# A change to a kernel

A Trainium2 kernel in raw Bass. Each change is traced through the code before it is run; then its result is given, and at the end why.

## The inputs

From the reference program:

~~~python
D_MODEL = 1024
BATCH = 1
SEQ = 512
DEPTH = 1
HEAD_DIM = 64
RET_HEADS = 8
DSA_HEADS = 8
RET_WIDTH = RET_HEADS * HEAD_DIM
DSA_WIDTH = DSA_HEADS * HEAD_DIM
MIX_WIDTH = RET_WIDTH + DSA_WIDTH
IDX_HEADS = 8
IDX_DIM = 64
TOPK_MAX = 256
RET_CHUNK = 128
Q_BLOCK = 128
D_FF = 2816
CONV_WIDTH = 3
ROPE_THETA = 10000.0
EPS = 1e-6
IN_SIZES = (RET_WIDTH, RET_WIDTH, RET_WIDTH, RET_WIDTH,
            DSA_WIDTH, HEAD_DIM, HEAD_DIM,
            IDX_HEADS * IDX_DIM, IDX_DIM, IDX_HEADS)
IN_WIDTH = 4 * RET_WIDTH + DSA_WIDTH + 2 * HEAD_DIM + IDX_HEADS * IDX_DIM + IDX_DIM + IDX_HEADS
DEPTH_2 = 2
N_A_LAYERS = DEPTH_2 // 2
N_B_LAYERS = DEPTH_2 - N_A_LAYERS
HGRN_EXPAND = 128
HGRN_HEADS = D_MODEL // HGRN_EXPAND
HGRN_DK = HGRN_EXPAND
HGRN_DV = D_MODEL // HGRN_HEADS
HGRN_D_KEY = HGRN_HEADS * HGRN_DK
HGRN_D_VAL = HGRN_HEADS * HGRN_DV
HGRN_CHUNK = 64
NSA_HEADS = 16
NSA_KV_HEADS = 4
NSA_GROUP = NSA_HEADS // NSA_KV_HEADS
N_BRANCH = 3
CMP_BLOCK = 32
def setup_inputs(seed=0):
    out = dict(first_inputs(seed))
    for name, value in second_inputs(seed + 1).items():
        if name != "x":
            out[name + "_2"] = value
    return out
def setup_inputs(seed=0):
    import zlib
    import numpy as np
    out = dict(_drawn_inputs(seed))
    spreads = {}
    factors = {'mix_norm_post': 3.308,
     'ffn_norm_pre': 3.174,
     'ffn_norm_post': 4.669,
     'conv_b': 6.691,
     'ada_b_2': 3.399,
     'norm_mix_2': 8.0,
     'norm_ffn_2': 8.0,
     'hgrn_out_norm_2': 8.0,
     'kv_ada_b_2': 8.0,
     'kv_norm_2': 27.059,
     'nsa_k_norm_2': 25.988,
     'cmp_pos_2': 30.129,
     'nsa_q_norm_2': 27.963}
    for name, (base, spread) in spreads.items():
        noise = np.random.default_rng([zlib.crc32(name.encode()), seed]).standard_normal(out[name].shape)
        drawn = base * np.exp(spread * noise) if base else spread * noise
        out[name] = __import__('jax').numpy.asarray(drawn.astype(out[name].dtype))
    for name, factor in factors.items():
        out[name] = (out[name] * factor).astype(out[name].dtype)
    return out
~~~

## The kernel

This version passes the check below. Parts that the changes do not touch are left out, as marked.

~~~python
from contextlib import ExitStack
import numpy as np
import concourse.bass as bass
from concourse import mybir
F32 = mybir.dt.float32
F32R = mybir.dt.float32r
I8 = mybir.dt.int8
ALU = mybir.AluOpType
ACT = mybir.ActivationFunctionType
AX = mybir.AxisListType.X
P = 128
S = 512
NT = S // P
D = 1024
KT = D // P
HD = 64
RH = 8
# ... lines 18 to 22 left out
REPLACED = -3e38
SCALE = HD ** -0.5
# ... lines 25 to 28 left out
NCMP = 31
# ... lines 30 to 37 left out
def shape_constants():
    f = np.float32
    inv = (f(10000.0) ** (-np.arange(0, HD, 2, dtype=f) / f(HD))).astype(f)
    ang = np.arange(S, dtype=f)[:, None] * inv[None, :]
    tok = lambda a: np.ascontiguousarray(a.reshape(NT, P, -1).transpose(1, 0, 2))
    rope = np.stack([tok(np.cos(ang)), tok(np.sin(ang)), tok(-np.sin(ang))], axis=1).astype(f)
    p = np.arange(P)
    j = np.arange(S)
    log_g = np.log(1.0 - 2.0 ** (-5.0 - np.arange(RH)))
    within = np.exp(log_g[None, :] * p[:, None])
    pair_head = np.where(p[:, None] < HD, 0, 1) + 2 * np.arange(RH // 2)[None, :]
    same = (p[:, None] < HD) == (p[None, :] < HD)
# ... lines 50 to 61 left out
    small = np.concatenate([np.eye(P), rope.reshape(P, -1), strip, cmp_bias.reshape(P, -1), (t >= 31) * 1.0], axis=1)
    return {"c_small": small.astype(f), "c_ret": ret.astype(f),
            "c_masks": np.stack(masks, 1).astype(f)}
def build(nc, io, out):
    ctx = ExitStack()
    with ctx:
# ... lines 68 to 99 left out
        qk_norm = sb("qk_norm", [P, 3, HD])
        cmp_norm = sb("cmp_norm", [P, HD])
        stat = sb("stat", [P, 256])
# ... lines 103 to 108 left out
        best = sb("best", [P, 3, 8])
        ident = small[:, 0:128]
        rope_t = small[:, 128:512].rearrange("p (k t d) -> p k t d", k=3, t=NT)
        strip = small[:, 512:1024]
        cmp_bias = small[:, 1024:1148].rearrange("p (t c) -> p t c", t=NT)
        row_valid = small[:, 1148:1152]
        def carve(sizes):
            at, got = 0, []
            for n in sizes:
                got.append(arena[:, at:at + n])
                at += n
            assert at <= 28160, at
            return got
        bank_full = [sem(f"bank_full{b}") for b in range(8)]
# ... lines 123 to 129 stand in the diff
            tables_done whole_done hi_done lo_done piece_done x_split hid_hi acc_done gate_row_in0 gate_row_in1
            acc_half zero_done keys_zero k_shifted rk_shifted x0_hi x0_split kv_staged x4_hi x4_split out_hi cmp_zero x_ready_v""".split()
        s = {n: sem(n) for n in names}
        bank_use, bank_fills, bank_frees, turn = {}, [0] * 8, [0] * 8, [0]
        def plan_bank(key, bank=None, counted=True):
            if bank is None:
                bank = turn[0]
                turn[0] = (bank + 1) % 8
            assert key not in bank_use, key
            bank_use[key] = (bank, bank_fills[bank], bank_frees[bank])
            bank_fills[bank] += counted
            bank_frees[bank] += 1
        FULL, FREE = bank_full, bank_free
# ... lines 143 to 147 left out
        def filled(eng, key):
            b, fill, _ = bank_use[key]
            eng.wait_ge(FULL[b], fill + 1)
            return ps[:, b]
        def full(key):
            return FULL[bank_use[key][0]]
        def free(key):
            return FREE[bank_use[key][0]]
        def evacuated(eng, key):
            b, _, f = bank_use[key]
            eng.wait_ge(FREE[b], f + 1)
        def own_order(eng, own):
            count = [0]
            def step(ins):
                ins.then_inc(own, 1)
                count[0] += 1
            def after(but=0):
                if count[0] > but:
                    eng.wait_ge(own, count[0] - but)
# ... lines 167 to 191 left out
        P1 = {"iq": [(2688, 512)], "kk": [(2560, 128), (3200, 72)], "aq": [(2048, 512)], "rk": [(512, 512)],
              "rq": [(0, 512)], "rv": [(1024, 512)], "rg": [(1536, 512)]}
        P1_ORDER = ["iq", "kk", "rv", "rk", "rq", "aq", "rg"]
        ROPED = ["iq", "kk", "rk", "rq", "aq"]
        INDEX_UNIT = P1_ORDER.index("rk")
# ... lines 197 to 208 left out
        ADA_N = {mj: n for n, mj in enumerate(ADA)}
# ... lines 210 to 235 left out
        def plan_ffn(i, w_up, w_down):
# ... lines 237 to 251 left out
            for g, (k0, n) in enumerate(down_groups):
# ... lines 253 to 262 left out
        def plan_out(name, w, n_in=KT):
            for kt in range(n_in):
                plan_bank((name, "T", kt))
# ... lines 266 to 273 left out
        def t_key(name, i, n):
            return (name, "T", i - i % 2 if copied_together(n) else i)
        def plan_attention(name, n_units, width):
            for i in range(n_units):
                plan_bank((name, "S", i), i % 2)
                if copied_together(width(i)):
                    if i % 2 == 0:
                        plan_bank((name, "T", i), 2 + i // 2 % 2)
                else:
                    plan_bank((name, "T", i), 2 + i % 2)
# ... lines 284 to 287 left out
        P1_PIECES = [(k, q) for k in range(len(P1_ORDER)) for q in range(4)]
        for k, name in enumerate(P1_ORDER):
# ... lines 290 to 298 left out
            if k and P1_ORDER[k - 1] in ROPED:
                for t in range(NT):
                    plan_bank((P1_ORDER[k - 1], "T", t), 4 * ((k - 1) % 2) + t)
            if k == INDEX_UNIT:
                for t in range(1, NT):
                    for h in range(RH):
                        plan_bank(("index", t, h), h % 4)
            plan_split_unit(name, together(*loads), (name, NT - 1))
        def p1_piece(w, k, q):
            n = sum(c for _, c in P1[P1_ORDER[k]])
# ... lines 309 to 312 left out
        for h in range(RH):
# ... lines 314 to 316 left out
        DSA_UNITS = [(t, h) for t in range(NT) for h in range(RH)]
# ... lines 318 to 337 left out
        for i in range(HH + 3):
# ... lines 339 to 343 left out
            if i >= 3:
                plan_bank(("mix2", "T", i - 3), 6 + i % 2)
# ... lines 346 to 373 left out
        for step in PREP:
# ... lines 375 to 400 left out
        T1 = {"rq": tiles4(a_rq), "rk": tiles4(a_rk), "aq": tiles4(a_aq), "iq": tiles4(a_iq),
              "kk": a_kk.rearrange("p (k n) -> p k n", k=2)}
        mixed = tiles4(a_xn)
        ret_tab = arena[:, 20800:21464]
        ret_key, ret_query, ret_query_2 = [ret_tab[:, RH * i:RH * i + RH] for i in range(3)]
        ret_carry, ret_causal = ret_tab[:, 24:536], ret_tab[:, 536:664]
        rk_tok = tiles4(a_iq)
# ... lines 408 to 413 left out
        rope_a, rope_b, rope_o = [a_tmp[:, i * 1024:(i + 1) * 1024].rearrange("p (j n) -> p j n", j=2) for i in range(3)]
        isc = [small2[:, 0:256], junk[:, 0:384], junk[:, 384:896]]
# ... lines 416 to 428 left out
        def ada_held(m, j):
            for i, held in ada_down.items():
                if (m, j) in held:
                    return ftmp[:, (2, 3, 0, 1)[held.index((m, j))]]
            return ada_acc[:, ADA_ROWS.index((m, j)) % 2]
# ... lines 434 to 497 left out
        MOD_READY = {m: i + 1 for i, m in enumerate(MOD_ORDER)}
# ... lines 499 to 506 left out
        def rows_of(odd):
            return slice(HD * odd, HD * odd + HD)
        def dsa_unit(i):
# ... lines 510 to 512 left out
            return dict(q=T1["aq"][r, h // 2, t * P:(t + 1) * P], k=T1["kk"][r, 0, 0:n], n=n,
                        bias=strip[:, 3 * P:] if t == 0 else sel_bias[t - 1],
                        v=lambda b: av_tok[:, b], slot=h)
        def nsa_unit(i):
# ... lines 517 to 520 left out
            return dict(q=qr_t[r, kp * 4 + g, t * P:(t + 1) * P], k=k_t[r, 2 * br + kp, 0:n], n=n,
                        bias=strip[:, 3 * P - t * P:],
                        v=lambda b: v_nsa[:, b, br, kp * P + ko * HD:kp * P + (ko + 1) * HD], slot=ko * 4 + g)
# ... lines 524 to 541 left out
        for stage in range(6):
# ... lines 543 to 545 left out
            for n, (half, t) in enumerate(PARTS[-1]):
# ... lines 547 to 559 left out
        def _(sp):
            for t in range(NT):
                sp.dma_start(x_tok[:, t], io["x"][0, t * P:(t + 1) * P, :]).then_inc(s[f"x_in{t}"], 16)
            def load_constants():
# ... lines 564 to 573 left out
                sp.dma_start(ret_tab, io["c_ret"]).then_inc(s["ret_tab_in"], 16)
# ... lines 575 to 581 left out
            for n, (pieces, _) in enumerate(units):
                if n == 1:
                    load_constants()
                for h in range(2):
# ... lines 586 to 589 left out
                        else:
                            sp.wait_ge(s[kind[1]], kind[2])
                    for dst, src in pieces[h]:
                        sp.dma_start(dst(ring[:, n % RING]), src).then_inc(landed[2 * (n % RING) + h], 16)
        @block.gpsimd
        def _(pool):
            g = nc.gpsimd
            g.memset(ones[:, :], 1.0).then_inc(s["ones_done"], 1)
            g.memset(av_tok[:, NT], 0.0).then_inc(s["zero_done"], 1)
            def load_row(src, i, n):
                pool.dma_start(row[:, i, :], src.partition_broadcast(P)).then_inc(s["row_in"], 16)
            load_row(io["mix_norm_post"][0], 0, 0)
            load_row(io["ffn_norm_post"][0], 1, 0)
# ... lines 603 to 608 stand in the diff
                w = ret_sT[h].rearrange("p (t n) -> p t n", t=NT)
                g.tensor_tensor(w, w, ret_causal.unsqueeze(1).broadcast_to([P, NT, P]), ALU.mult).then_inc(s["decayed"], 1)
            for t in range(NT):
                pool.wait_ge(s["ret_scaled"], t + 1)
                g.tensor_tensor(mixed[:, t, 0:512], mixed[:, t, 0:512], rg_tok[:, t], ALU.mult).then_inc(s["mixed_ready"], 1)
            load_gate(0)
            load_gate(1)
            pool.wait_ge(s["out_norm_in"], 16)
            for u in range(2):
                for t in range(NT):
                    evacuated(pool, ("hg", u, t))
                    w = sg_tok[:, t, u * 512:(u + 1) * 512].rearrange("p (h d) -> p h d", h=4)
                    g.tensor_tensor(w, w, out_norm[:, :].unsqueeze(1).broadcast_to([P, 4, P]), ALU.mult).then_inc(s["sg_done"], 1)
# ... lines 622 to 626 left out
            for j in range(3):
                gain = qk_norm[:, j, :].rearrange("p (q d) -> p q d", q=2)
                cos, sin, nsin = [rope_t[:, i] for i in range(3)]
                for q in range(2):
                    g.tensor_tensor(rope_g[:, j, :, 32 * q:32 * q + 32], cos, gain[:, q:q + 1].broadcast_to([P, NT, HD // 2]), ALU.mult)\
                        .then_inc(s["tables_done"], 1)
                g.tensor_tensor(rope_g[:, j, :, 64:96], nsin, gain[:, 1:2].broadcast_to([P, NT, HD // 2]), ALU.mult).then_inc(s["tables_done"], 1)
                g.tensor_tensor(rope_g[:, j, :, 96:128], sin, gain[:, 0:1].broadcast_to([P, NT, HD // 2]), ALU.mult).then_inc(s["tables_done"], 1)
# ... lines 635 to 640 left out
            for i in range(len(NSA_GROUPS)):
# ... lines 642 to 646 left out
                g.tensor_tensor(w, w, n_tmp[:, i % 2], ALU.add).then_inc(s["nsa_added"], 1)
        @block.scalar
        def _(act):
# ... lines 650 to 654 left out
            for name, r in VEC_ROWS:
                src = io[name]
                src = src.rearrange("a (k p) -> (a k) p", p=P) if len(src.shape) == 2 else src.rearrange("(k p) -> k p", p=P)
                act.dma_start(vec_rows[vec_at[name]:vec_at[name] + r, :], src).then_inc(s["vec_rows_in"], 16)
# ... lines 659 to 679 left out
            def y_square(stage, t, half):
# ... lines 681 to 687 left out
                else:
                    act.wait_ge(s["y_sq"], 2 * NT * stage + PARTS[stage].index((0, t)) + 1)
# ... lines 690 to 725 left out
            def norm_out(i):
                if i in MIXER_NORM:
                    if i:
                        act.wait_ge(s["mod_ready"], MOD_READY[NORM_MOD[i]])
# ... lines 730 to 737 left out
                if i in FFN_NORM:
                    if i >= 2:
                        act.wait_ge(s["mod_ready"], MOD_READY[NORM_MOD[i]])
# ... lines 741 to 748 left out
                act.wait_ge(s["mod_ready"], MOD_READY[NORM_MOD[i]])
# ... lines 750 to 758 left out
            def high(key, src, to=w_hi):
                if key in highs:
                    return
                highs.add(key)
# ... lines 763 to 766 left out
                a.activation(to[:, n % depth, 0:src.shape[-1]], src, ACT.Copy).then_inc(s["hi_done"], 1)
            def out_parts(n, name):
                for kind, i in OUT_STEPS:
                    if kind == "x":
                        p = filled(act, (name, "T", i))
# ... lines 772 to 802 left out
            def ffn(i):
# ... lines 804 to 823 left out
                for g, (k0, n) in enumerate(down_groups):
# ... lines 825 to 837 left out
            def attention(name, between):
                unit_of, n_units, (L, PB, PT, OT), base = ATT[name]
                for i in range(n_units + 8):
                    if i < n_units:
# ... lines 842 to 849 left out
                        a.activation(PB[:, i % 4, 0:u["n"]], L[:, i % 4, 0:u["n"]], ACT.Exp, scale=-1.0,
                                     bias=neg_max[:, i % 8:i % 8 + 1],
                                     accum_out=den[:, (i // 8) % 2, u["slot"]:u["slot"] + 1]).then_inc(s["p_ready"], 1)
# ... lines 853 to 862 left out
            def pt_out(name, i):
# ... lines 864 to 867 left out
                p = filled(act, (name, "T", i))
                a.activation(PT[:, i % 4, 0:n], p[:, 0:n], ACT.Copy).then_inc(free((name, "T", i)), 1)
# ... lines 870 to 873 left out
            def p1_out(k, t):
                name = P1_ORDER[k]
# ... lines 876 to 879 left out
                p = filled(act, (name, "T", t))
                if name == "kk":
                    a.activation(T1["kk"][:, :, t * P:(t + 1) * P], p[:, 0:2 * P].rearrange("p (k n) -> p k n", k=2), ACT.Copy)\
                        .then_inc(free((name, "T", t)), 1)
                    return
                a.activation(T1[name][:, :, t * P:(t + 1) * P], p.rearrange("p (k n) -> p k n", k=4), ACT.Copy)\
                    .then_inc(free((name, "T", t)), 1)
            def index_relu(t):
                n = (t + 1) * P
                for h in range(RH):
                    i = RH * (t - 1) + h
                    p = filled(act, ("index", t, h))
                    if i >= 2:
                        act.wait_ge(s["rel_used"], i - 1)
                    a.activation(rel[:, i % 2, 0:n], p[:, 0:n], ACT.Relu).then_inc(free(("index", t, h)), 1)
            for g, (k, q) in enumerate(P1_PIECES):
                w = arrived(act, P1_ORDER[k], (q // 2,))
                high((P1_ORDER[k], q), p1_piece(w, k, q), w0_hi)
                if g >= 5 and P1_ORDER[P1_PIECES[g - 5][0]] != "rv":
                    p1_out(P1_PIECES[g - 5][0], P1_PIECES[g - 5][1])
                if k == INDEX_UNIT and q:
# ... lines 901 to 903 left out
            for h in range(RH):
                p = filled(act, ("ret_s", h))
                a.activation(ret_sT[h], p, ACT.Copy).then_inc(free(("ret_s", h)), 1)
            for t in range(NT):
                p = filled(act, ("ret_o", t))
                a.activation(mixed[:, t, 0:512], p, ACT.Copy).then_inc(s["ret_square"], 1)
                a.activation(ret_sq[:, t], p, ACT.Square).then_inc(free(("ret_o", t)), 1)
            def ret_root(i):
                if i == RH + 7:
                    act.wait_ge(s["ret_rms"], 1)
                    a.activation(stat[:, 64:96], stat[:, 32:64], ACT.Sqrt, scale=1.0 / HD, bias=eps[:, :]).then_inc(s["ret_square"], 1)
# ... lines 915 to 949 left out
            for g, (key, k) in enumerate(H_PIECES):
# ... lines 951 to 965 left out
            for i in range(HH + 3):
# ... lines 967 to 973 left out
                if i >= 3:
                    p = filled(act, ("mix2", "T", i - 3))
# ... lines 976 to 985 left out
            def n_result(key, k):
# ... lines 987 to 996 left out
                ins = a.activation(raw[:, k, 6 * u:6 * u + n], p[:, 0:n * HD].rearrange("p (h d) -> p h d", h=n), ACT.Copy)
# ... lines 998 to 1000 left out
            def raw_root(done, heads):
                act.wait_ge(s["raw_done"], done)
                sums, roots = [stat[:, at:at + 96].rearrange("p (t h) -> p t h", t=NT)[:, :, heads] for at in (32, 128)]
                a.activation(roots, sums, ACT.Sqrt, scale=1.0 / HD, bias=eps[:, :]).then_inc(s["raw_rms"], 1)
            for g, (key, k) in enumerate(N_PIECES):
# ... lines 1006 to 1019 left out
            for what in PREP:
# ... lines 1021 to 1023 left out
                if what[0] == "q":
                    i = what[1]
                    t, j = Q_CHUNKS[i]
                    for b, dst in enumerate((qn_t, qr_t)):
# ... lines 1028 to 1030 left out
                if what == ("q", 4):
                    act.wait_ge(s["cmp_sq"], 1)
                    a.activation(stat[0:NCMP, 248:252], stat[0:NCMP, 244:248], ACT.Sqrt, scale=1.0 / HD, bias=eps[0:NCMP, :])\
# ... lines 1034 to 1057 left out
        def _(dve):
# ... lines 1059 to 1061 left out
            def bcast(ap, shape):
                return ap.broadcast_to(shape)
# ... lines 1064 to 1106 left out
            def y_weighted(stage, half, t):
# ... lines 1108 to 1110 left out
                dve.wait_ge(s["y_sq"], 2 * NT * stage + PARTS[stage].index((half, t)) + 1)
                dve.wait_ge(s["row_in"], 32)
                v.tensor_tensor(STAGE_Y[stage][:, t, f], p, row[:, stage, f], ALU.mult).then_inc(free(key), 1)
            def y_added(stage, t):
                dve.wait_ge(s["y_sq"], 2 * NT * stage + PARTS[stage].index((1, t)) + 1)
# ... lines 1116 to 1119 left out
                v.scalar_tensor_tensor(x_tok[:, t], STAGE_Y[stage][:, t], stat[:, 24 + t:25 + t], x_tok[:, t], ALU.mult, ALU.add)\
# ... lines 1121 to 1148 left out
            def gated_added(stage, half, t):
                evacuated(dve, part_key(stage, half, t))
                f = slice(half * HALF, (half + 1) * HALF)
                v.tensor_tensor(x_tok[:, t, f], x_tok[:, t, f], STAGE_Y[stage][:, t, f], ALU.add).then_inc(s["x_ready_v"], 1)
# ... lines 1153 to 1185 left out
            def out_low(n, name, i):
                dve.wait_ge(s["out_hi"], KT * n + i + 1)
                p = filled(dve, (name, "T", i))
                v.tensor_tensor(x_lo[:, i], p, x_hi[:, i].bitcast(F32), ALU.subtract).then_inc(free((name, "T", i)), 1)
# ... lines 1190 to 1195 left out
            def ada_term(m, j, k):
# ... lines 1197 to 1199 left out
                if k == 0:
                    if n >= 2 and (m, j) in ADA_ROWS and ADA_ROWS.index((m, j)) >= 2:
                        filled(dve, ("ada",) + ADA_ROWS[ADA_ROWS.index((m, j)) - 2])
# ... lines 1203 to 1208 left out
                ins = v.scalar_tensor_tensor(acc, w[:, k], c_act[:, k:k + 1], acc, ALU.mult, ALU.add)
# ... lines 1210 to 1215 left out
            def ada_out(m, j):
                p = filled(dve, ("ada", m, j))
                if j >= 4:
                    dve.wait_ge(s[f"gate_row_in{m % 2}"], 16 * (m // 2 + 1))
                    r = row[:, m % 2, (j - 4) * HALF:(j - 3) * HALF]
                    v.tensor_tensor(r, p, r, ALU.add).then_inc(free(("ada", m, j)), 1)
# ... lines 1222 to 1225 left out
            def ada_columns(i):
                p = filled(dve, ("ada_columns", i))
                after()
                for n, (m, j) in enumerate(ada_down[i]):
# ... lines 1230 to 1234 left out
            def ada_column(m, j, p, done):
                dst = mod[:, m, 1, 4 * j:4 * j + 4] if j < 2 else mod[:, m, 0, 4 * (j - 2):4 * (j - 1)]
                ins = v.tensor_tensor(dst, p, vec[:, BIAS + 24 * m + 4 * j:BIAS + 24 * m + 4 * j + 4], ALU.add)
# ... lines 1238 to 1241 left out
            def ada_gain(m, j):
                if j >= 2:
                    raw_col = mod[:, m, 0, 4 * (j - 2):4 * (j - 1)]
                    ins = v.scalar_tensor_tensor(mod[:, m, 0, 4 * (j - 2):4 * (j - 1)], raw_col, 1.0,
                                                 MOD_GAIN[m][:, 4 * (j - 2):4 * (j - 1)], ALU.add, ALU.mult)
                    if j == 3:
                        ins.then_inc(s["mod_ready"], 1)
                    else:
                        step(ins)
            def low(key, src, to=w_lo, hi=w_hi):
                if key in lows:
                    return
                lows.add(key)
                n = split_at[key]
                dve.wait_ge(s["hi_done"], n + 1)
                width, depth = src.shape[-1], to.shape[1]
                v.tensor_tensor(to[:, n % depth, 0:width], src, hi[:, n % depth, 0:width].bitcast(F32), ALU.subtract).then_inc(s["lo_done"], 1)
# ... lines 1259 to 1261 left out
            def up_taps(i, u, tiles):
                for q in tiles:
# ... lines 1264 to 1269 left out
                    step(v.scalar_tensor_tensor(buf[:, 1:S], p[:, 0:S - 1], vec[:, CONV + 44 + n:CONV + 45 + n],
                                                buf[:, 1:S], ALU.mult, ALU.add))
                    after()
                    v.scalar_tensor_tensor(buf[:, 2:S], p[:, 0:S - 2], vec[:, CONV + n:CONV + 1 + n],
                                           buf[:, 2:S], ALU.mult, ALU.add).then_inc(free(("up", i, u, q)), 1)
# ... lines 1275 to 1285 left out
            def ffn(i):
# ... lines 1287 to 1310 left out
                for k in (FT - 2, FT - 1):
                    hid_ready(dve, i, k)
                for g, (k0, n) in enumerate(down_groups):
                    w = arrived(dve, ("down", i, g), (0,))
                    for k in range(k0, k0 + n):
                        if k == k0 + n // 2:
                            arrived(dve, ("down", i, g), (1,))
                        low(("down", i, k), in_halves(w, n // 2, PIECE)[:, (k - k0) // (n // 2), (k - k0) % (n // 2)])
                        if k >= 2:
                            hid_low(i, k)
                    for mj in ada_down.get(i, [])[g:g + 1]:
                        ada_sum(*mj)
            def hid_low(i, k):
# ... lines 1324 to 1334 stand in the diff
                if read is None:
                    step(ins)
                else:
                    ins.then_inc(free(read), 1)
                    evacuated(dve, read)
                after()
            def raw_squares(t, h0, n):
                w = raw[:, t, h0:h0 + n, :]
                sq = junk[:, 0:n * HD].rearrange("p (h d) -> p h d", h=n)
                step(v.tensor_tensor(sq, w, w, ALU.mult))
                after()
                v.tensor_reduce(stat[:, 32 + 24 * t + h0:32 + n + 24 * t + h0], sq, AX, ALU.add).then_inc(s["raw_done"], 1)
                raw_sums[0] += 1
                dve.wait_ge(s["raw_done"], raw_sums[0])
            raw_sums = [0]
            def attention(name, bias_ready, finish):
                unit_of, n_units, (L, PB, PT, _), base = ATT[name]
                for i in range(n_units + 8):
                    if i < n_units:
# ... lines 1354 to 1356 left out
                        if i >= 4:
                            dve.wait_ge(s["p_ready"], base + i - 3)
                        v.tensor_tensor_reduce(L[:, i % 4, 0:u["n"]], p[:, 0:u["n"]], u["bias"], -SCALE, 3e38,
                                               ALU.add, ALU.min, neg_max[:, i % 8:i % 8 + 1]).then_inc(free((name, "S", i)), 1)
# ... lines 1361 to 1368 left out
                            v.tensor_copy(PT[:, (j - 1) % 4:j % 4 + 1, 0:n], pt[:, 0:2 * n].rearrange("p (q n) -> p q n", q=2))\
                                .then_inc(free(key), 1)
                        else:
                            v.tensor_copy(PT[:, j % 4, 0:n], pt[:, 0:n]).then_inc(free(key), 1)
                    if i >= 15 and i % 8 == 7:
                        finish((i - 15) // 8, base)
            v.memset(eps[:, :], EPS).then_inc(s["e_done"], 1)
            p = filled(dve, "vec")
            v.tensor_copy(vec[:, 0:CONV], p[:, 0:CONV]).then_inc(free("vec"), 1)
            norm(0)
            def roped(k, t):
                name = P1_ORDER[k]
                n = NT * ROPED.index(name) + t
# ... lines 1382 to 1388 stand in the diff
                    for j, c in enumerate((0, 128)):
                        rope(p[:, c:c + 64], t, a[:, 64 * j:64 * j + 64], b[:, 64 * j:64 * j + 64], 1, (name, t) if j else None)
# ... lines 1391 to 1400 stand in the diff
                for h in range(RH):
                    i = RH * (t - 1) + h
                    evacuated(dve, ("index", t, h))
                    if h:
                        dve.wait_ge(s["rel_used"], i)
                        v.scalar_tensor_tensor(w, rel[:, i % 2, 0:n], iw[:, t, h:h + 1], w, ALU.mult, ALU.add).then_inc(s["rel_used"], 1)
                    else:
# ... lines 1408 to 1413 stand in the diff
                    step(v.max(best[:, t - 1], isc[t - 1]))
            def pick_replace(tiles=range(1, NT)):
                for t in tiles:
                    after(len(tiles) - 1)
                    step(v.match_replace(isc[t - 1], best[:, t - 1], isc[t - 1], REPLACED))
            for k, q in P1_PIECES:
                w = arrived(dve, P1_ORDER[k], (q // 2,))
                low((P1_ORDER[k], q), p1_piece(w, k, q), w0_lo, w0_hi)
                if (k, q) == (0, 3):
                    p = filled(dve, "vec2")
                    v.tensor_copy(vec[:, CONV:416], p[:, CONV:416]).then_inc(free("vec2"), 1)
                    dve.wait_ge(s["ident_in"], 16)
                    dve.wait_ge(s["consts_in"], 32)
                    step(v.tensor_copy(masks[:, :, :], mask_rows))
                    dve.wait_ge(s["c_act_done"], 1)
                if k and P1_ORDER[k - 1] in ROPED:
                    roped(k - 1, q)
                if (k, q) == (INDEX_UNIT, 0):
                    dve.wait_ge(s["ret_tab_in"], 16)
                    for t in range(NT):
                        p = filled(dve, ("rv", t))
                        v.tensor_tensor(rv_tok[:, t].rearrange("p (h d) -> p h d", h=RH), p.rearrange("p (h d) -> p h d", h=RH),
                                        bcast(ret_key.unsqueeze(2), [P, RH, HD]), ALU.mult).then_inc(free(("rv", t)), 1)
                if k == INDEX_UNIT and q:
                    index_sum(q)
# ... lines 1439 to 1449 stand in the diff
                    p = filled(dve, ("ret_kv", t))
                    R = ret_R[:, t]
                    if t == 0:
                        v.tensor_tensor(R, p, ret_carry, ALU.mult).then_inc(free(("ret_kv", t)), 1)
                        evacuated(dve, ("ret_kv", t))
                    else:
                        v.tensor_tensor(R, p, ret_R[:, t - 1], ALU.add).then_inc(free(("ret_kv", t)), 1)
                        evacuated(dve, ("ret_kv", t))
                        v.tensor_tensor(R, R, ret_carry, ALU.mult).then_inc(s["ret_carried"], 1)
                        dve.wait_ge(s["ret_carried"], t)
            def pick_bias(t):
                w = isc[t - 1]
                v.tensor_scalar(sel_bias[t - 1], w, REPLACED / 2, NEG, ALU.is_ge, ALU.mult).then_inc(s["picked"], 1)
            after()
            for r in range(EARLY_ROUNDS, TOPK // 8):
                pick_max((1, 2))
                pick_replace((1, 2))
                if r == EARLY_ROUNDS + 1:
# ... lines 1468 to 1472 left out
            def by_token(w):
                return bcast(w.unsqueeze(1), [P, NT, RH])
            def dsa_bias(i):
                if i < LATE_PICKS:
                    (pick_replace if i % 2 else pick_max)((3,))
                if i == LATE_PICKS:
                    after()
                    pick_bias(3)
                if i % RH == 0 and i // RH >= 1:
                    dve.wait_ge(s["picked"], i // RH)
                sums, r = [stat[:, at:at + 32].rearrange("p (t h) -> p t h", t=NT) for at in (32, 96)]
                t = i - RH
                if 0 <= t < NT:
                    evacuated(dve, ("ret_o", t))
                    step(v.tensor_reduce(sums[:, t], ret_sq[:, t].rearrange("p (h d) -> p h d", h=RH), AX, ALU.add))
                if t == NT:
                    after()
                    v.tensor_tensor(sums, sums, by_token(ret_query_2), ALU.mult).then_inc(s["ret_rms"], 1)
                if t == 11:
                    dve.wait_ge(s["ret_square"], NT + 1)
                    step(v.reciprocal(stat[:, 96:128], stat[:, 64:96]))
                if t == 12:
                    after()
                    step(v.tensor_tensor(r, r, by_token(ret_query), ALU.mult))
                t = i - LATE_PICKS - 1
                if 0 <= t < NT:
                    after()
                    w = mixed[:, t, 0:512].rearrange("p (h d) -> p h d", h=RH)
                    v.tensor_tensor(w, w, bcast(r[:, t].unsqueeze(2), [P, RH, HD]), ALU.mult).then_inc(s["ret_scaled"], 1)
            def dsa_finish(g, base):
                dve.wait_ge(s["p_ready"], base + 8 * (g + 1))
                step(v.reciprocal(rden[:, g % 2], den[:, g % 2]))
                p = filled(dve, ("dsa", "B", g))
                after()
                v.tensor_tensor(mixed[:, g, 512:1024].rearrange("p (h d) -> p h d", h=RH), p.rearrange("p (h d) -> p h d", h=RH),
                                bcast(rden[:, g % 2].unsqueeze(2), [P, RH, HD]), ALU.mult).then_inc(free(("dsa", "B", g)), 1)
            attention("dsa", dsa_bias, dsa_finish)
            out_parts(0, "mix1")
            post_norm(0)
            norm(1)
            ffn(0)
# ... lines 1514 to 1522 left out
            for g, (key, k) in enumerate(H_PIECES):
# ... lines 1524 to 1538 left out
            for lv in range(-1, LEVELS):
                if 0 <= lv < LEVELS - 1:
                    span_level(lv + 2)
                for g in range(PAIRS):
# ... lines 1543 to 1545 left out
                    if lv < 0:
                        v.tensor_tensor(HQ[:, pair], HQ[:, pair], HG[:, pair], ALU.mult).then_inc(s["q_scaled"], 1)
                        v.tensor_tensor(diag[:, pair].rearrange("p h (s n) -> p (h s) n", s=NT), p.rearrange("p h (s n) -> p (h s) n", s=NT),
                                        bcast(ident.unsqueeze(1), [P, 2 * NT, P]), ALU.mult).then_inc(free(("lev", lv, g)), 1)
# ... lines 1550 to 1556 left out
                    v.tensor_tensor(k, k, bcast(e[:, :, 1:2], [P, n, c]), ALU.mult).then_inc(s["k_scaled"], 1)
                    v.tensor_tensor(q, q, bcast(e[:, :, 0:1], [P, n, c]), ALU.mult).then_inc(s["q_scaled"], 1)
                    m = masks[:, lv + 1, :].rearrange("p (b q c) -> p b q c", q=2, c=c)[:, :, 1]
                    v.copy_predicated(blocks(diag[:, pair], c)[:, :, :, 1], bcast(m.unsqueeze(1), [P, 2 * NT, P // (2 * c), c]),
                                      blocks(p, c)[:, :, :, 1]).then_inc(free(("lev", lv, g)), 1)
                    if lv == LEVELS - 1:
                        dve.wait_ge(s["q_scaled"], 4 * (lv + 1) + g + 1)
                        after()
                        v.tensor_tensor(k8[:, pair], HK[:, pair, 0:P], bcast(spans[7][:, pair, 1:2], [P, 2, P]), ALU.mult)
                        v.tensor_tensor(q8[:, pair], HQ[:, pair, 3 * P:S], bcast(spans[7][:, pair, 2:3], [P, 2, P]), ALU.mult)\
                            .then_inc(s["far_scaled"], 1)
            dve.wait_ge(s["sg_done"], 8)
            for i in range(HH + 3):
# ... lines 1570 to 1574 left out
                if 1 <= i <= HH:
# ... lines 1576 to 1584 left out
                    v.tensor_tensor(w, w, bcast(r.unsqueeze(2), [P, NT, P]), ALU.mult).then_inc(free(("ho", h)), 1)
# ... lines 1586 to 1596 left out
            def cmp_window(j):
                p = filled(dve, ("kvc", 0, j))
                for q in range(2):
                    for par in range(2):
                        d = slice(64 * par, 64 * par + 64)
                        w = p[64 * q:64 * q + 64, :]
                        src = bass.AP(w.tensor, w.offset + par, [w.ap[0], [2, 16], [16, NCMP]])
                        pos = vec[d, POS + 32 * (j // 2):POS + 32 * (j // 2) + 32].rearrange("p (r e) -> p r e", e=2)[:, :, par:par + 1]
                        ins = v.tensor_tensor(win[d, j // 2, :, 2 * (j % 2) + q, :], src, bcast(pos, [64, 16, NCMP]), ALU.add)
# ... lines 1606 to 1622 left out
            def raw_scale(done, heads):
                dve.wait_ge(s["raw_rms"], done)
                sums, roots = [stat[:, at:at + 96].rearrange("p (t h) -> p t h", t=NT)[:, :, heads] for at in (32, 128)]
                step(v.reciprocal(sums, roots))
                after()
            def rope_gained(src, t, j, a, b, heads):
                cos = rope_g[:, j, t, 0:64].rearrange("p (q d) -> p q d", q=2)
                sv, av, bv = [w.rearrange("p (h q d) -> p h q d", h=heads, q=2) for w in (src, a, b)]
                step(v.tensor_tensor(av, sv, bcast(cos.unsqueeze(1), [P, heads, 2, HD // 2]), ALU.mult))
                step(v.tensor_tensor(bv[:, :, 0], sv[:, :, 1], bcast(rope_g[:, j, t:t + 1, 64:96], [P, heads, HD // 2]), ALU.mult))
                step(v.tensor_tensor(bv[:, :, 1], sv[:, :, 0], bcast(rope_g[:, j, t:t + 1, 96:128], [P, heads, HD // 2]), ALU.mult))
            def k_chunk(t):
                a, b = n_a[:, t % 2], n_b[:, t % 2]
                step(v.tensor_tensor(a.rearrange("p (h d) -> p h d", h=8), raw[:, t, 16:24, :],
                                     bcast(stat[:, 48 + 24 * t:56 + 24 * t].unsqueeze(2), [P, 8, HD]), ALU.mult))
# ... lines 1638 to 1643 left out
                v.tensor_tensor(ko[:, t], b, ko[:, t], ALU.add).then_inc(s["rope2_done"], 1)
            K_CHUNK_AT = {(("nq", 0), 7): 0, (("nq", 1), 1): 1, (("nq", 1), 7): 2, (("nq", 2), 1): 3}
            for g, (key, k) in enumerate(N_PIECES):
# ... lines 1647 to 1658 left out
            step(v.tensor_scalar(gates_e[:, :, :], gates_e[:, :, :], 1.0, None, ALU.add))
# ... lines 1660 to 1662 left out
            def cmp_sums():
# ... lines 1664 to 1675 left out
                v.tensor_reduce(stat[0:NCMP, 244:248], kc_tok, AX, ALU.add).then_inc(s["cmp_sq"], 1)
            def cmp_keys():
# ... lines 1678 to 1680 left out
                step(v.tensor_tensor(kc_tok, kc_raw.rearrange("p (h d) -> p h d", h=4),
                                           bcast(stat[0:NCMP, 252:256].unsqueeze(2), [NCMP, 4, HD]), ALU.mult))
                after()
                dve.wait_ge(s["cmp_pos_in"], 64)
                v.tensor_tensor(kc_tok, kc_tok, bcast(cmp_norm[0:NCMP, :].unsqueeze(1), [NCMP, 4, HD]), ALU.mult).then_inc(s["cmp_tok"], 1)
# ... lines 1686 to 1691 left out
            def q_norm(i):
# ... lines 1693 to 1696 left out
                for ko_ in range(2):
                    r = stat[:, 32 + 24 * t + 8 * j + 4 * ko_:36 + 24 * t + 8 * j + 4 * ko_]
                    v.tensor_tensor(a[:, :, ko_], raw[:, t, 8 * j + 4 * ko_:8 * j + 4 * ko_ + 4, :], bcast(r.unsqueeze(2), [P, 4, HD]), ALU.mult)\
                        .then_inc(s["raw_norm"], 1)
            def q_chunk(i):
# ... lines 1702 to 1709 left out
                v.tensor_tensor(n_o[:, i % 2], n_b[:, i % 2], n_o[:, i % 2], ALU.add).then_inc(s["rope2_done"], 1)
# ... lines 1711 to 1719 left out
            for i in range(len(GROUPS) + 2):
                if i < len(GROUPS):
# ... lines 1722 to 1726 left out
                    v.tensor_tensor(L.rearrange("p (q g) c -> p g q c", q=2), p.rearrange("p (g q c) -> p g q c", g=4, q=2)[:, :, :, 0:NCMP],
                                    bcast(cmp_bias[:, t].unsqueeze(1).unsqueeze(1), [P, 4, 2, NCMP]), ALU.add).then_inc(free(("cS", i)), 1)
# ... lines 1729 to 1731 left out
                    v.tensor_tensor(L, L, bcast(fac[:, 32:40].unsqueeze(2), [P, 8, NCMP]), ALU.subtract).then_inc(s["cmp_l"], 1)
                if 1 <= i <= len(GROUPS):
# ... lines 1734 to 1736 left out
                    step(v.tensor_reduce(fac[:, 40:48], cp[:, (i - 1) % 2, :, 0:NCMP], AX, ALU.add))
# ... lines 1738 to 1742 left out
                if i >= 2:
# ... lines 1744 to 1747 left out
                    v.tensor_tensor(nsa_tok[:, t, kp * 512:(kp + 1) * 512].rearrange("p (h d) -> p h d", h=8),
                                    p.rearrange("p (h d) -> p h d", h=8), bcast(f.unsqueeze(2), [P, 8, HD]), ALU.mult)\
# ... lines 1750 to 1752 left out
            def nsa_finish(g, base):
                t, kp, br = NSA_GROUPS[g]
                dve.wait_ge(s["p_ready"], base + 8 * (g + 1))
# ... lines 1756 to 1762 left out
                v.tensor_tensor(n_tmp[:, g % 2].rearrange("p (q g d) -> p g q d", q=2, g=4), p.rearrange("p (g q d) -> p g q d", g=4, q=2),
                                bcast(rden[:, g % 2].rearrange("p (q g) -> p g q", q=2).unsqueeze(3), [P, 4, 2, HD]),
# ... lines 1765 to 1772 left out
        def _(pe):
# ... lines 1774 to 1787 left out
            def turn(src, key):
                b = open_bank(key)
                for t in range(NT):
                    ins = tr(b[:, t * P:(t + 1) * P], src(t), ident)
# ... lines 1792 to 1834 left out
            def ffn(i):
# ... lines 1836 to 1884 left out
                if i in ada_down:
                    b = open_bank(("ada_columns", i))
                    for n, mj in enumerate(ada_down[i]):
# ... lines 1888 to 1890 left out
            def attention(name, ready):
                unit_of, n_units, (L, PB, PT, OT), base = ATT[name]
                for j in range(n_units // 2 + 4):
# ... lines 1894 to 1899 left out
                    for i in (2 * j - 4, 2 * j - 3):
                        if 0 <= i < n_units:
                            u = unit_of(i)
                            pe.wait_ge(s["p_ready"], base + i + 1)
# ... lines 1904 to 1933 left out
            def out_gemm(name, src, wait):
                wait()
                for kt in range(KT):
                    turn(lambda t: src[:, t, kt * P:(kt + 1) * P], (name, "T", kt))
                piece_gemm(name)
            def piece_gemm(name):
                for u in range(2):
                    bs = [None] * NT
                    keys = [(name, u, t) for t in range(NT)]
                    for q in range(4 if u == 0 else 2):
                        if u == 0:
                            for kt in (2 * q, 2 * q + 1):
                                evacuated(pe, (name, "T", kt))
# ... lines 1947 to 1950 left out
            def index_score(t, h):
                if (t, h) == (1, 0):
                    for nm in ("iq", "kk"):
                        for tt in range(NT):
                            evacuated(pe, (nm, "T", tt))
                b = open_bank(("index", t, h))
                r = rows_of(h % 2)
                mm(b[:, 0:(t + 1) * P], T1["iq"][r, h // 2, t * P:(t + 1) * P], T1["kk"][r, 1, 0:(t + 1) * P],
                   start=True, stop=True).then_inc(full(("index", t, h)), 1)
            for k, q in P1_PIECES:
                name = P1_ORDER[k]
                if k == 0:
                    pe.wait_ge(s["x0_split"], 2 * q + 2)
                if q == 0:
                    bs = [None] * NT
                scores = (lambda i, t=q + 1: index_score(t, i)) if k == INDEX_UNIT and q < NT - 1 else None
                split_piece(name, q, [(name, t) for t in range(NT)], bs, sum(c for _, c in P1[name]), x0_lo, w0_hi, w0_lo, beside=scores)
                if (k, q) == (0, 2):
                    other_rows()
# ... lines 1970 to 1976 stand in the diff
                    for c in range(nb):
                        ins = tr(b[:, c * P:(c + 1) * P], turned[:, c * P:(c + 1) * P], ident)
                    ins.then_inc(full((before, "T", q)), 1)
            for tt in range(NT):
                evacuated(pe, ("rv", tt))
            for t in range(NT - 1):
                b = open_bank(("ret_kv", t))
                for g in range(4):
                    c = slice(g * P, (g + 1) * P)
                    ins = mm(b[:, c], rk_tok[:, t, c], rv_tok[:, t, c], start=True, stop=True)
                ins.then_inc(full(("ret_kv", t)), 1)
            for nm in ("rk", "rq", "aq"):
                for tt in range(NT):
                    evacuated(pe, (nm, "T", tt))
            for g in range(RH // 2):
                banks = [open_bank(("ret_s", 2 * g + q)) for q in range(2)]
                for m in range(NT):
                    c = slice(m * P, (m + 1) * P)
                    for q in range(2):
                        ins = mm(banks[q][:, c], T1["rk"][rows_of(q), g, c], T1["rq"][rows_of(q), g, c], start=True, stop=True)
# ... lines 1997 to 1999 left out
            pe.wait_ge(s["ret_carried"], 2)
            obs = [open_bank(("ret_o", t)) for t in range(NT)]
            for h in range(RH):
                f = slice(h * HD, (h + 1) * HD)
                pe.wait_ge(s["decayed"], h + 1)
                for t in range(NT):
# ... lines 2006 to 2008 left out
                    if h == RH - 1:
                        ins.then_inc(full(("ret_o", t)), 1)
            attention("dsa", None)
            def wait_mix1():
                pe.wait_ge(s["mixed_ready"], NT)
# ... lines 2014 to 2060 left out
            for i in range(HH + 3):
# ... lines 2062 to 2089 left out
                if i >= 3:
# ... lines 2091 to 2093 left out
                    turn(lambda t: v_tok[:, t, (i - 3) * P:(i - 2) * P], ("mix2", "T", i - 3))
# ... lines 2095 to 2138 left out
            def cmp_second():
# ... lines 2140 to 2144 left out
                for kv in range(2):
                    for kh in range(NSA_KV):
                        for n in range(2):
                            ins = mm(b[0:NCMP, kv * 256 + kh * HD:kv * 256 + (kh + 1) * HD], h1[:, kv, n, kh], w2_sb[:, kv, n, :],
# ... lines 2149 to 2156 left out
            def q_turn(i):
                for n, src in enumerate((n_a, n_o)):
# ... lines 2159 to 2163 left out
                    for c in range(4):
                        ins = tr(b[:, c * P:(c + 1) * P], src[:, i % 2, c * P:(c + 1) * P], ident)
# ... lines 2166 to 2211 left out
def kernel(**inputs):
# ... lines 2213 to 2218 left out
    for name, a in given.items():
        arrays[f"in_{name}"] = a
        io[name] = nc.dram_tensor(f"in_{name}", a.shape, mybir.dt.from_np(a.dtype), kind="ExternalInput").ap()
# ... lines 2222 to 2225 left out
~~~

## The check

Each version is built for the chip and then run in the instruction-level simulator with its race detector on. The run must end, and the outputs must be finite and agree with the reference within bounds. A version can fail by a data race, a semaphore race, a deadlock, NaN or inf, wrong values, a read of memory that it has not written, or a refusal by the build. The simulator fills memory that was never written with NaN and refuses most reads of bytes that still belong to an earlier tile. The race detector takes semaphore waits and drains, with what follows from them, as order. Queue order serves between TensorE's matmuls and transposes, except in the row-tile case below; on another engine it does not order a compute instruction's write after an earlier compute instruction's read, whatever the distance. It also counts as data races, when nothing orders them, two engines on one PSUM bank and 32-partition quadrant, reads included; two matmuls from different row tiles of one tiling mode into one bank and quadrant; and two Pool instructions in which different Q7 cores both read or both write the same 16 partitions, the cores being counted from each operand's start partition. A wait on an engine's compute instruction covers its earlier compute instructions. Most reads of SBUF or PSUM bytes last written under another tensor's name are refused, padding included.

## Change 1, to the kernel above

~~~diff
--- before.py
+++ after.py
@@ -123,7 +123,7 @@
         bank_free = [sem(f"bank_free{b}") for b in range(8)]
         landed = [sem(f"landed{r}") for r in range(2 * RING)]
         names = """ident_in consts_in x_in0 x_in1 x_in2 x_in3 vec_rows_in rows_in out_norm_in cmp_pos_in row_in out_done c_act_done ones_done norm_rms xn_ready
-            mod_ready rope_done ret_tab_in ret_carried ret_scaled decayed rel_used picked ret_square ret_rms mixed_ready p_ready
+            mod_ready rope_done rope_mul kk_roped ret_tab_in ret_carried ret_scaled decayed rel_used picked ret_square ret_rms mixed_ready p_ready
             pv_done y_rms y_sq act_step dve_step hid_gate hid_done sg_done f_abs f_done logf_done k_done
             q_scaled k_scaled far_scaled ho_gated ho_rms cmp_sq cmp_rms cmp_tok cmp_l cmp_p raw_done
             raw_rms raw_norm rope2_done nsa_added u_done e_done conv_pre kvraw w2_in
@@ -603,6 +603,17 @@
             def load_gate(m):
                 pool.wait_ge(s["x_ready_v"], STAGE_DONE[m])
                 pool.dma_start(row[:, m % 2, :], io["ada_b_2"][m, 2 * D:3 * D].partition_broadcast(P)).then_inc(s[f"gate_row_in{m % 2}"], 16)
+            for i, (name, t) in enumerate([(name, t) for name in ROPED if name != "kk" for t in range(NT)]):
+                n = NT * ROPED.index(name) + t
+                if (name, t) == ("rk", 0):
+                    for h in range(4, RH):
+                        evacuated(pool, ("index", NT - 1, h))
+                pool.wait_ge(s["rope_mul"], 2 * (i + 1))
+                evacuated(pool, (name, t))
+                o = rk_tok[:, t] if name == "rk" else rope_o[:, n % 2]
+                if n >= 2:
+                    filled(pool, (ROPED[(n - 2) // NT], "T", (n - 2) % NT))
+                g.tensor_tensor(o, rope_a[:, n % 2], rope_b[:, n % 2], ALU.add).then_inc(s["rope_done"], 1)
             pool.wait_ge(s["ret_tab_in"], 16)
             for h in range(RH):
                 evacuated(pool, ("ret_s", h))
@@ -1324,11 +1335,16 @@
                 dve.wait_ge(s["hid_hi"], FT * i + k + 1)
                 hi, lo = hid_parts(k)
                 v.tensor_tensor(lo, hid[:, k], hi.bitcast(F32), ALU.subtract).then_inc(s["x_split"], 1)
-            def rope(src, t, a, b, heads, read=None):
+            def rope(src, t, a, b, heads, read=None, elsewhere=False):
                 cos, sin, nsin = [rope_t[:, i, t] for i in range(3)]
                 sv = src.rearrange("p (h q d) -> p h q d", h=heads, q=2)
                 av = a.rearrange("p (h q d) -> p h q d", h=heads, q=2)
                 bv = b.rearrange("p (h q d) -> p h q d", h=heads, q=2)
+                if elsewhere:
+                    v.tensor_tensor(av, sv, bcast(cos.unsqueeze(1).unsqueeze(1), [P, heads, 2, HD // 2]), ALU.mult).then_inc(s["rope_mul"], 1)
+                    v.tensor_tensor(bv[:, :, 0], sv[:, :, 1], bcast(nsin.unsqueeze(1), [P, heads, HD // 2]), ALU.mult).then_inc(s["rope_mul"], 1)
+                    v.tensor_tensor(bv[:, :, 1], sv[:, :, 0], bcast(sin.unsqueeze(1), [P, heads, HD // 2]), ALU.mult).then_inc(free(read), 1)
+                    return
                 step(v.tensor_tensor(av, sv, bcast(cos.unsqueeze(1).unsqueeze(1), [P, heads, 2, HD // 2]), ALU.mult))
                 step(v.tensor_tensor(bv[:, :, 0], sv[:, :, 1], bcast(nsin.unsqueeze(1), [P, heads, HD // 2]), ALU.mult))
                 ins = v.tensor_tensor(bv[:, :, 1], sv[:, :, 0], bcast(sin.unsqueeze(1), [P, heads, HD // 2]), ALU.mult)
@@ -1382,7 +1398,7 @@
                 p = filled(dve, (name, t))
                 if n >= 2:
                     filled(dve, (ROPED[(n - 2) // NT], "T", (n - 2) % NT))
-                a, b, o = rope_a[:, n % 2], rope_b[:, n % 2], rk_tok[:, t] if name == "rk" else rope_o[:, n % 2]
+                a, b, o = rope_a[:, n % 2], rope_b[:, n % 2], rope_o[:, n % 2]
                 if name == "kk":
                     step(v.tensor_copy(av_tok[:, t], p[:, 64:128]))
                     step(v.tensor_scalar(iw[:, t], p[:, 192:200], (RH * HD) ** -0.5, None, ALU.mult))
@@ -1391,10 +1407,9 @@
                     av = a[:, 0:128].rearrange("p (j d) -> p j d", j=2).unsqueeze(2)
                     bv = b[:, 0:128].rearrange("p (j d) -> p j d", j=2).unsqueeze(2)
                     v.tensor_tensor(o[:, 0:256].rearrange("p (j q d) -> p j q d", j=2, q=2), bcast(av, [P, 2, 2, HD]),
-                                    bcast(bv, [P, 2, 2, HD]), ALU.add).then_inc(s["rope_done"], 1)
+                                    bcast(bv, [P, 2, 2, HD]), ALU.add).then_inc(s["kk_roped"], 1)
                 else:
-                    rope(p, t, a, b, 8, (name, t))
-                    v.tensor_tensor(o, a, b, ALU.add).then_inc(s["rope_done"], 1)
+                    rope(p, t, a, b, 8, (name, t), elsewhere=True)
             def index_sum(t):
                 n = (t + 1) * P
                 w = isc[t - 1]
@@ -1408,6 +1423,14 @@
                         v.tensor_scalar(w, rel[:, i % 2, 0:n], iw[:, t, h:h + 1], None, ALU.mult).then_inc(s["rel_used"], 1)
                 dve.wait_ge(s["rel_used"], RH * t)
                 step(v.tensor_tensor(w[:, t * P:n], w[:, t * P:n], strip[:, 3 * P:], ALU.add))
+            def early_picks(n):
+                for i in range(n, n + 4):
+                    t = i % 3 + 1
+                    after(2)
+                    if i % 6 < 3:
+                        step(v.max(best[:, t - 1], isc[t - 1]))
+                    else:
+                        step(v.match_replace(isc[t - 1], best[:, t - 1], isc[t - 1], REPLACED))
             def pick_max(tiles=range(1, NT)):
                 for t in tiles:
                     after(len(tiles) - 1)
@@ -1439,11 +1462,8 @@
                 if k > INDEX_UNIT:
                     if q == 0:
                         after()
-                    if q % 2 == 0:
-                        pick_max()
-                    else:
-                        pick_replace()
-            EARLY_ROUNDS = 2 * (len(P1_ORDER) - 1 - INDEX_UNIT)
+                    early_picks(4 * (NT * (k - 1 - INDEX_UNIT) + q))
+            EARLY_ROUNDS = 4 * NT * (len(P1_ORDER) - 1 - INDEX_UNIT) // 6
             LATE_PICKS = 2 * (TOPK // 8 - EARLY_ROUNDS)
             def ret_states():
                 for t in range(NT - 1):
@@ -1970,7 +1990,10 @@
                 if k and P1_ORDER[k - 1] in ROPED:
                     before = P1_ORDER[k - 1]
                     i = NT * ROPED.index(before) + q
-                    pe.wait_ge(s["rope_done"], i + 1)
+                    if before == "kk":
+                        pe.wait_ge(s["kk_roped"], q + 1)
+                    else:
+                        pe.wait_ge(s["rope_done"], i + 1 - (NT if i >= NT else 0))
                     b = open_bank((before, "T", q))
                     turned = rk_tok[:, q] if before == "rk" else rope_o[:, i % 2]
                     nb = 2 if before == "kk" else 4
~~~

### Trace

1. Hunks in order.
 - Names: adds `rope_mul`, `kk_roped`.
 - Pool: a new 16-trip loop adds `rope_a` and `rope_b` into `rope_o` or `rk_tok`, incrementing `rope_done`.
 - `rope`: an `elsewhere` path with two `rope_mul` increments and one `free(read)`.
 - `roped`: kk counts on `kk_roped`; other units leave the final add to Pool.
 - `early_picks`: four picks per piece on `isc` and `best`.
 - `EARLY_ROUNDS` becomes `4 * NT * (...) // 6`, and `LATE_PICKS` follows from it.
 - PE: the wait before the transposes is split between the two semaphores.

2. Semaphore counts for the roped tiles. ROPED gives iq n=0..3, kk 4..7, rk 8..11, rq 12..15, aq 16..19. Pool trip i=0 (iq 0) waits `rope_mul` >= 2; i=4 (rk 0) waits 10; i=15 (aq 3) waits 32. The Vector engine issues 16 non-kk tiles at two increments each, total 32, in the same order. PE for rk 0 has i=8 and waits 8+1-4=5, which Pool trip 4 supplies. For aq 3 it waits 20-4=16, the last. kk waits `kk_roped` 1..4. Each semaphore has one incrementing engine. The counts match.

3. Is the third multiply complete before Pool adds? `evacuated(pool, (name, t))` waits for the bank's free count, and that increment is on the third multiply. `rope_mul` covers the first two. The read is ordered.

4. Can the Vector engine overwrite `rope_a` slot n%2 while Pool reads it? Before tile n it runs `filled(dve, (ROPED[(n - 2) // NT], "T", ...))`. PE fills that bank only after `rope_done` or `kk_roped` for n-2, so Pool's add is complete. For n=4 (kk 0) this is iq 2; for n=8 it is kk 2. Both close through PE.

5. Pool's writes. `rope_o[:, n % 2]` is guarded by the same `filled` on Pool: n=12 waits rk T 2, later than kk T 2, the last reader of slot 0. `rk_tok` is `tiles4(a_iq)`, which `index_score` reads as `T1["iq"]`. Pool waits for `("index", 3, h)`, h=4..7, to be evacuated, hence after the last of those matmuls. The operands are SBUF only, which suits GpSimd: the Trainium skill's PSUM page says GpSimd has no PSUM access, and the multiplies from PSUM stay on the Vector engine. One PSUM tensor input per multiply is legal.

6. Deadlock on Pool? Its loop precedes the `ret_tab_in` and `ret_s` work, and `ret_s` comes after all of P1. The banks it waits on are filled and freed inside P1. No cycle appears in the printed lines.

7. `early_picks` order. i=0,1,2 are `max` on tiles 1,2,3; i=3,4,5 are `match_replace`; i=6 is `max` on tile 1 again. Each depends on the step three earlier, and `after(2)` leaves at most two steps unfinished. Other steps in between only tighten it. k=4 gives i=0..15, k=6 ends at i=47: 48 picks, 6 per round, 8 full rounds. `EARLY_ROUNDS` = 4*4*3//6 = 8, against 2*3 = 6 before. The selection itself stays whole.

8. What else hangs on `LATE_PICKS`? It is 2*(TOPK//8 - EARLY_ROUNDS), so it falls by 4. TOPK is in a line left out, but the old code bounds it. `dsa_bias` waits `picked` >= 3 at i=24, and `pick_bias(3)` runs at i=LATE_PICKS, so the old value was at most 24. The old code also needed the scaled results after `r` is made, at i=RH+12=20, so LATE_PICKS+1 >= 20 (at equality the write precedes in the same call). The value is even, so it lay in 20..24. The use of `strip` only for t == 0, with selection for t >= 1, points to TOPK=128: old value 2*(16-6)=20, new value 2*(16-8)=16.

9. `dsa_bias` with 16. Picks on tile 3 run for i=0..15, eight rounds, and `pick_bias(3)` at i=16 precedes the wait at i=24. The other schedule is fixed by RH:
 - i=8..11: sums of `ret_sq`.
 - i=12: `ret_rms`.
 - i=19: `v.reciprocal(stat[:, 96:128], stat[:, 64:96])`.
 - i=20: `v.tensor_tensor(r, r, by_token(ret_query), ALU.mult)`.

 The consumer is `t = i - LATE_PICKS - 1`, so it now runs at i=17,18,19,20 rather than 21..24. It multiplies `mixed[:, t, 0:512]` by `bcast(r[:, t]...)`, with `r` = `stat[:, 96:128]`.

10. Does anything write `stat[:, 96:128]` before i=17? In the printed lines the reciprocal at i=19 is the first writer in program order; the printed earlier use is columns 24 to 27. The norm bodies and any initial fill of `stat` are left out. On the printed lines, i=17 multiplies `mixed[:, 0, 0:512]` by never-written columns, which the simulator holds as NaN. `after()` cannot help, since the producer has not been issued. i=18 repeats it for t=1; i=19 uses the bare reciprocal without `ret_query`; only i=20 (t=3) gets the right factor.

11. A secondary hazard: at i=19 the scaling reads `r[:, 2]`, with only `ret_scaled` on it, and at i=20 the Vector engine writes all of `r`. `after()` at i=20 reaches the last step, the reciprocal, issued before that read. The Vector engine waits for the S-bank fill of unit 20 only after that write. No printed line orders this write after the read, so a race is also open, but later than i=17.

12. Weighing. The move of the add to Pool is closed by steps 2 to 6 and the picks by step 7. The fault is the shifted schedule: `LATE_PICKS` now leads the consumer of `r` ahead of its producer, on every schedule. The first event is the read of unwritten `stat` columns at i=17, and had older data stood there the values would be wrong. The forecast is failure by a read of memory not yet written.

Verdict before the run: it reads memory that it has not written, or goes out of bounds (chance of passing: 4 in 100).

### Result

The version read memory that it had not written, or went out of bounds.

~~~text
RuntimeError: Attempt to read data for sbuf tensor stat (id: 33) accessed memory that's uninitialized
~~~

## Trying a fix

Steps 9 and 10 found this fault: the message's uninitialized `stat` read fits `r`, columns 96 to 128, at i=17 with `LATE_PICKS` likely 16. Scaling must follow the multiply by `ret_query` at i=RH+12=20; bounding the offset keeps the eight early rounds.

~~~diff
--- before.py
+++ after.py
@@ -1515,5 +1515,5 @@
                     after()
                     step(v.tensor_tensor(r, r, by_token(ret_query), ALU.mult))
-                t = i - LATE_PICKS - 1
+                t = i - max(LATE_PICKS, RH + 12) - 1
                 if 0 <= t < NT:
                     after()
~~~

Scaling now runs at i=21 to 24, behind the reciprocal at 19 and the multiply at 20, and `after()` waits for the latter. This also closes step 11's race and likely restores the passing version's schedule. The picks keep their count. What remains is `pick_bias(3)` at i=16, four calls earlier, over a `sel_bias` whose place is left out, and a race from the Pool adds that the first fault hid, through left-out reuse of scratch. Both look less likely than a pass. Chance of passing: 84 in 100.

The patched version passed the check.

The pass confirms that the scaling came too early, and the patch cures the fault. `RH + 12` is 20, so within step 8's bounds the first trip is i=21. The change stays whole; only the scaling gives up its earlier start. The value 16 and the worry over `sel_bias` rest on left-out lines. The pass covers the Pool adds and the picks only together with the patch, and that version was not run on a chip.

## Why change 1 failed

The deciding rule comes from the check: most reads of bytes that nothing has written are refused, this Vector engine multiply's read of `r` among them. An `after()` in front of the read orders it only behind steps already issued, so it cannot stand in for a producer that comes later in the program.

Before the change the value of `LATE_PICKS` itself protected the scaling. Within step 8's bounds it put the first scaling, at i = `LATE_PICKS` + 1, after the `ret_query` multiply, which is fixed by RH, although no line tied the two together.

A chip would be harmed too, by the code's own order: with `LATE_PICKS` at 16, tiles 0 and 1 would be scaled by leftover bytes and tile 2 without `ret_query`. Not run there.

The trace in hindsight. Steps 9 and 10 decided it, and what they say of the order of reads and writes holds. Step 10's aside that columns 24 to 27 are an earlier use is wrong: `y_added` works on a stage's output, and `post_norm(0)` is called after the attention; the printed uses before the reciprocal are columns 32 to 95.

Step 8 rested on a guess, since TOPK is left out. Its printed bounds of 20 to 24 for the old `LATE_PICKS` put the new value at 16 to 20. Of the even values there, only 16 lets the scaling read `r` before the reciprocal, so the failing run supports the choice. Step 10 noted that the norm bodies are left out; the message closes that doubt.

Step 11's race was not reached by the first run, and an earlier case goes unnamed: the reciprocal at i = 19 writes `r` after the read at i = 18, and no printed line orders the two. The patched version has neither, as both writes precede i = 21. Its pass also bears out steps 2 to 7 for the check.

To carry over. When a change alters a derived constant such as `LATE_PICKS`, list every schedule line that uses it and recompute each consumer's first trip against producers fixed by other constants.
